# A change to a kernel

A Trainium2 kernel in raw Bass. Each change is traced through the code before it is run; then its result is given, and at the end why.

## The inputs

From the reference program:

~~~python
D_MODEL = 1024
BATCH = 1
SEQ = 512
DEPTH = 2
GRID_W = 64
CTX_LEN = 256
HEAD_DIM = 64
ROPE_THETA = 10000.0
EPS = 1e-6
Q_BLOCK = 128
A_Q_HEADS = 8
A_KV_HEADS = 2
A_WIDTH = A_Q_HEADS * HEAD_DIM
A_KV_WIDTH = A_KV_HEADS * HEAD_DIM
B_WIDTH = D_MODEL // 2
B_WINDOWS = (2, 4, 8, 16)
B_GROUPS = len(B_WINDOWS)
B_GROUP_W = B_WIDTH // B_GROUPS
EVEN_IN = A_WIDTH + 2 * A_KV_WIDTH + B_WIDTH
EVEN_MIX = A_WIDTH + B_WIDTH
C_Q_HEADS = 16
C_KV_HEADS = 4
C_WIDTH = C_Q_HEADS * HEAD_DIM
C_KV_WIDTH = C_KV_HEADS * HEAD_DIM
ODD_IN = C_WIDTH + 2 * C_KV_WIDTH
WINDOW = 128
N_SIDE = WINDOW // Q_BLOCK
BAND_BLOCKS = 2 * N_SIDE + 1
BAND_LEN = BAND_BLOCKS * Q_BLOCK
FFN_HIDDEN = int(math.ceil(8 * D_MODEL / 3 / 256)) * 256
N_EVEN = (DEPTH + 1) // 2
N_ODD = DEPTH // 2
NORM_EPS = 1e-6
A_HEADS = 8
A_NOPE = 64
A_ROPE = 32
A_KV_RANK = 128
A_V_DIM = 64
A_SCALE = (A_NOPE + A_ROPE) ** -0.5
IDX_HEADS = 8
IDX_DIM = 64
TOPK_MAX = 256
B_HEADS = 4
B_QK_DIM = 64
C_HEADS = 16
def setup_inputs(seed=0):
    out = dict(first_inputs(seed))
    for name, value in second_inputs(seed + 1).items():
        if name != "x":
            out[name + "_2"] = value
    return out
def setup_inputs(seed=0):
    import zlib
    import numpy as np
    out = dict(_drawn_inputs(seed))
    spreads = {}
    factors = {'g_pre_mix': 2.685,
     'we_q_gain': 8.0,
     'we_k_gain': 8.0,
     'wo_sink': 64.0,
     'norm_mix_2': 6.447,
     'norm_ffn_2': 6.014,
     'norm_final_2': 8.096,
     'ev_kv_gain_2': 8.0,
     'ev_lambda_2': 7.579,
     'ev_subln_2': 8.0,
     'od_cmp_pe_2': 4.639}
    for name, (base, spread) in spreads.items():
        noise = np.random.default_rng([zlib.crc32(name.encode()), seed]).standard_normal(out[name].shape)
        drawn = base * np.exp(spread * noise) if base else spread * noise
        out[name] = __import__('jax').numpy.asarray(drawn.astype(out[name].dtype))
    for name, factor in factors.items():
        out[name] = (out[name] * factor).astype(out[name].dtype)
    return out
~~~

## The kernel

This version passes the check below. Parts that the changes do not touch are left out, as marked.

~~~python
import math
from contextlib import ExitStack, contextmanager
import numpy as np
import concourse.bass as bass
from concourse import mybir
F32 = mybir.dt.float32
F32R = mybir.dt.float32r
BF16 = mybir.dt.bfloat16
ALU = mybir.AluOpType
ACT = mybir.ActivationFunctionType
AX = mybir.AxisListType
P = 128
D = 1024
DC = D // P
SEQ = 512
CTX = 256
TOK = SEQ + CTX
# ... lines 18 to 29 left out
X_ONLY = [(0, SEQ)]
X_CTX = [(0, SEQ), (SEQ, TOK)]
FFN_CHUNKS = [(0, 8), (8, 16), (16, 22)]
# ... lines 33 to 40 left out
    def __init__(self, eng, sem):
        self.eng, self.sem, self.n, self.i, self.per, self.base = eng, sem, 0, None, 0, 0
# ... lines 43 to 48 left out
    def link(self, ins):
        self.eng.wait_ge(self.sem, self.mark(ins))
# ... lines 51 to 65 left out
        self.sems = {}
# ... lines 67 to 90 left out
    def at(self, name, shape, dt, offset):
        return self.nc.alloc_sbuf_tensor_at(name, shape, dt, offset=self.base0 + offset)
# ... lines 93 to 95 left out
    def __init__(self, kit):
        self.kit = kit
        self.prev = self.next = None
        kit.stages.append(self)
    def sync(self, sp):
        pass
    def tensor(self, pe):
        pass
    def vector(self, dve, chain):
        pass
    def scalar(self, act, chain):
        pass
    def gpsimd(self, pool, chain):
        pass
# ... lines 110 to 117 left out
    def gpsimd(self, pool, chain):
        k = self.kit
        ahead = {"w_lo_ready": 2, "slab_mm": 2, "psum_free0": 1, "psum_free1": 1, "o_free": 2}
        for name in k.counted:
            pool.sem_inc(k.sems[name], 1 + ahead.get(name, 0))
class Pre:
    def __init__(self, kit, cols, shift, groups, hi, lo, twice=False):
        self.kit, self.cols, self.shift, self.groups, self.hi, self.lo, self.twice = kit, cols, shift, groups, hi, lo, twice
        self.T = groups[-1][1]
        self.shift_at = (SEQ, TOK + 2) if twice else (self.T,)
        self.b = {n: kit.reserve(n, c) for n, c in (("pre_hi", DC), ("pre_lo", DC), ("mean_ready", 1), ("r_ready", 1))}
# ... lines 129 to 139 left out
            dve.wait_ge(self.kit.sems["pre_hi"], self.b["pre_hi"] + 1)
            for at in self.shift_at:
                dve.tensor_tensor(self.lo[:, :, at:at + 2], src if n == 2 else src.to_broadcast([P, DC, 2]), self.hi[:, :, at:at + 2].bitcast(F32), ALU.subtract)
    def columns(self, t0, t1):
        return slice(t0 + 2, t1 + 2) if self.twice and t0 >= SEQ else slice(t0, t1)
    def act_hi(self, act, c, m=None):
        k = self.kit
        at = slice(c, c + 1) if isinstance(c, int) else bass.ds(c, 1)
        for j, (t0, t1) in enumerate(self.groups):
            ins = act.activation(self.hi[:, at, self.columns(t0, t1)], k.x[:, at, t0:t1], ACT.Identity, bias=0.0, scale=self.cols[:, j, at])
        ins.then_inc(k.sems["pre_hi"], 1)
    def dve_lo(self, dve, c):
        k = self.kit
        at = slice(c, c + 1) if isinstance(c, int) else bass.ds(c, 1)
        dve.wait_ge(k.sems["pre_hi"], c + (self.b["pre_hi"] + 1))
        for j, (t0, t1) in enumerate(self.groups):
            ins = dve.scalar_tensor_tensor(self.lo[:, at, self.columns(t0, t1)], k.x[:, at, t0:t1], self.cols[:, j, at], self.hi[:, at, self.columns(t0, t1)].bitcast(F32), ALU.mult, ALU.subtract)
        ins.then_inc(k.sems["pre_lo"], 1)
    def act_factor(self, act, chain):
        k, T = self.kit, self.T
        act.wait_ge(k.sems["mean_ready"], self.b["mean_ready"] + 1)
        inverse_root(act, chain, k, k.n_r[:, :T], flat(k.ps[:, 4:6])[:, :T]).then_inc(k.sems["r_ready"], 1)
class Modulation(Stage):
    TILES = 16
# ... lines 164 to 170 left out
        self.pre = Pre(kit, kit.scale_mix[:, 0], kit.shift_mix[:, 0], X_CTX, kit.h_hi, kit.h_lo)
    def sync(self, sp):
        k = self.kit
        def chunk(c):
            sp.dma_start(k.mod_ring[:, c], self.w[c]).then_inc(k.sems[f"mod_in{c}"], 16)
        for dst, src in self.cols_in:
            sp.dma_start(dst, src).then_inc(k.sems["cols_in"], 16)
        chunk(0)
        for dst, src in self.x_in:
# ... lines 180 to 182 left out
        for dst, src in self.consts_in:
# ... lines 184 to 187 left out
        for dst, src in self.rest_in:
# ... lines 189 to 195 left out
    def gpsimd(self, pool, chain):
        k = self.kit
        pool.memset(k.silu_c[:], 0.0).then_inc(k.sems["silu_0"], 1)
        self.next.first_low(pool)
# ... lines 200 to 250 left out
        modulated(k, dve, 0, "scale_mix", (0, 1)).then_inc(k.sems["mod_done"], 1)
# ... lines 252 to 256 left out
    part = ("shift_mix", "scale_mix", "gate_mix", "shift_ffn", "scale_ffn", "gate_ffn").index(name)
    gain = (None, 0, 1, None, 2, 3)[part]
    dst = (k.shift_mix, k.scale_mix, k.gate_mix, k.shift_ffn, k.scale_ffn, k.gate_ffn)[part]
# ... lines 260 to 269 left out
    def __init__(self, kit, w, first, count, per, groups, parts, gated=False):
        self.kit, self.w, self.first, self.per, self.groups, self.parts = kit, w, first, per, groups, parts
        self.turns, self.ops = count // per, per * len(groups)
        self.double = not gated
        self.b_done = kit.reserve("mrow_done", self.turns)
# ... lines 275 to 283 left out
        act.wait_ge(k.sems["mrow_done"], self.b_done + (m if not self.double else max(m - 1, 0) if isinstance(m, int) else m - 1))
# ... lines 285 to 300 left out
        dve.sem_inc(k.sems["mrow_done"], 1)
    def finish(self, dve, chain):
        k = self.kit
        at = slice(self.first, self.first + self.turns * self.per)
# ... lines 305 to 307 left out
        for l, name, groups in self.parts:
# ... lines 309 to 319 left out
def means(pe, k, bank, squares, T, start=True, stop=True):
    for g, (t0, t1) in enumerate(((0, SEQ), (SEQ, T))[:1 + (T > SEQ)]):
        ins = pe.matmul(k.ps[:, bank + g, 0:t1 - t0], k.ones[:], squares[:, t0:t1], start=start, stop=stop, skip_group_check=True)
    return ins
def inverse_root(act, chain, k, out, mean):
    chain.link(act.activation(out, mean, ACT.Ln, bias=k.eps[:, 0:1]))
    return act.activation(out, out, ACT.Exp, scale=-0.5)
class Gate(Stage):
    def __init__(self, kit, groups, cols, norm_cols, shift, hi, lo, twice=False):
        super().__init__(kit)
        self.groups, self.cols, self.T = groups, cols, groups[-1][1]
        kit.stages[-2].feed(self)
        self.b = {n: kit.reserve(n, c) for n, c in (("y_mean", 1), ("y_rstd", 1), ("gate_t", DC), ("gate_x", DC), ("sq_ready", DC), ("sq_used", DC - 1))}
        self.pre = Pre(kit, norm_cols, shift, groups, hi, lo, twice)
    def pe_squares(self, pe, c):
        k = self.kit
        pe.wait_ge(k.sems["sq_ready"], self.b["sq_ready"] + c + 1)
        means(pe, k, 4, k.n_sq[:, c % 2], self.T, c == 0, c == DC - 1).then_inc(k.sems["sq_used"] if c < DC - 1 else k.sems["mean_ready"], 1)
    def scalar(self, act, chain):
        k, T, b = self.kit, self.T, self.b
        act.wait_ge(k.sems["y_mean"], b["y_mean"] + 1)
        r = flat(k.ps[:, 6:8])[:, :T]
        inverse_root(act, chain, k, r, r).then_inc(k.sems["y_rstd"], 1)
        self.pre.act_shift(act, chain)
        for c in range(DC):
            act.wait_ge(k.sems["gate_x"], b["gate_x"] + c + 1)
# ... lines 346 to 348 left out
                act.wait_ge(k.sems["sq_used"], b["sq_used"] + c - 1)
            act.activation(k.n_sq[:, c % 2, :T], k.x[:, c, :T], ACT.Square, scale=D ** -0.5).then_inc(k.sems["sq_ready"], 1)
# ... lines 351 to 354 left out
        k, T, b = self.kit, self.T, self.b
        r = flat(k.ps[:, 6:8])
        dve.wait_ge(k.sems["y_rstd"], b["y_rstd"] + 1)
# ... lines 358 to 360 left out
            ins.then_inc(k.sems["gate_t"], 1)
# ... lines 362 to 365 left out
            dve.wait_ge(k.sems["gate_t"], b["gate_t"] + c + 1)
            dve.tensor_tensor(k.x[:, c, :T], k.x[:, c, :T], k.n_t[:, c % 2, :T], ALU.add).then_inc(k.sems["gate_x"], 1)
        self.pre.dve_lo(dve, DC - 1)
class Norm(Stage):
    def __init__(self, kit, src, cols, dst):
        super().__init__(kit)
        self.src, self.cols, self.dst, self.T = src, cols, dst, SEQ
        kit.stages[-2].feed(self)
        self.b = {n: kit.reserve(n, 1) for n in ("y_mean", "y_rstd")}
    def scalar(self, act, chain):
        k, r = self.kit, flat(self.kit.ps[:, 6:8])[:, :self.T]
        act.wait_ge(k.sems["y_mean"], self.b["y_mean"] + 1)
        inverse_root(act, chain, k, r, r).then_inc(k.sems["y_rstd"], 1)
    def vector(self, dve, chain):
        k, b, T = self.kit, self.b, self.T
        r = flat(k.ps[:, 6:8])
        dve.wait_ge(k.sems["y_rstd"], b["y_rstd"] + 1)
        for c in range(DC):
            dve.scalar_tensor_tensor(self.dst[:, c], self.src[:, c, 0:T], self.cols[:, 0, c:c + 1], r[:, 0:T], ALU.mult, ALU.mult)
class Linear(Stage):
    def __init__(self, kit, w, hi, lo, groups, mode, dst=None, segs=None, rows=None, norm=None, post=None, tiles=None, close=False, latent=()):
        super().__init__(kit)
        self.rows, self.norm, self.post = rows, norm, post
        self.step = 1 if close else 2
        self.few_rows = rows is not None and mode != "gated" and rows.turns < w.shape[0]
        self.order, self.beside, self.latent, self.to = tiles, None, latent, None
        self.feeds = False
        self.w, self.hi, self.lo, self.mode, self.dst = w, hi, lo, mode, dst
        self.tokens = groups
        self.M, self.KT, self.T = w.shape[0], w.shape[2] // P, groups[-1][1]
        self.shifted = norm is not None and norm.shift is not None
        self.halves = self.shifted and self.T == SEQ
        self.groups = [(0, SEQ // 2), (SEQ // 2, SEQ + 2)] if self.halves else ([(0, SEQ), (SEQ + 2, TOK + 4)] if norm.twice else [(0, SEQ), (SEQ, TOK + 2)]) if self.shifted else groups
        self.segs = segs or [(0, self.M, 1.0)]
        M = self.M
# ... lines 401 to 404 left out
        self.b_mm = kit.reserve("slab_mm", M)
# ... lines 406 to 416 left out
        self.beside = beside
        self.b_out = self.kit.reserve("tile_out", self.M)
    def main(self, s):
        k = self.kit
        return k.ps[:, 2 * s:2 * s + 2, 0:SEQ // 2] if self.halves else flat(k.ps[:, self.step * s:self.step * s + self.step])[:, :self.T]
    def like(self, ap):
        return ap[:, :self.T].rearrange("p (a b) -> p a b", a=2) if self.halves else ap[:, :self.T]
    def columns(self, m):
        return [(0, SEQ // 2), (SEQ // 2, SEQ + 2)] if m in self.latent else self.groups
    def shift_sums(self, s):
        return self.kit.ps[:, 2 * s + 1, SEQ // 2:SEQ // 2 + 2]
    def feed(self, to=None):
        self.feeds, self.to = True, to
        self.b_out, self.b_sq, self.b_sum = (self.kit.reserve(n, self.M - int(n == "sq_used" and to is not None)) for n in ("tile_out", "sq_ready", "sq_used"))
    def square(self, act, m, e):
        k, T = self.kit, self.T
        act.activation(k.f_sq[:, e % 2, :T].unsqueeze(1), self.tile(m), ACT.Square, scale=D ** -0.5).then_inc(k.sems["sq_ready"], 1)
    def tile(self, m):
        m = self.order[m] if self.order else m
        return self.dst[:, bass.ds(m, 1) if not isinstance(m, int) else slice(m, m + 1), :self.T]
    def slot(self, e):
        return (self.n0 + e) % 2
    def slabs(self, eng, body, m0=0, m1=None):
# ... lines 440 to 465 left out
    def high(self, act, m, i, e):
        k, s = self.kit, self.slot(e)
        act.wait_ge(k.sems[f"raw_in{s}"], self.turn(i, e) * 16 + 16)
        act.wait_ge(k.sems["slab_mm"], m + (self.b_mm - 1))
        act.activation(k.w_hi[:, s, 0:self.KT * P], k.w_raw[:, s, 0:self.KT * P], ACT.Copy).then_inc(k.sems["w_hi_ready"], 1)
# ... lines 471 to 473 left out
    def empty(self, eng, scale, m, e, last=False):
# ... lines 475 to 478 left out
        if self.norm:
            r = k.n_r[:, :T].unsqueeze(1)
            if self.latent and m in self.latent:
                tokens, two = X_ONLY, lambda ap: ap.rearrange("p (a b) -> p a b", a=2)
# ... lines 483 to 486 left out
            if self.shifted:
# ... lines 488 to 492 left out
                if self.beside:
                    ins.then_inc(k.sems["tile_out"], 1)
            elif self.beside:
                ins.then_inc(k.sems["tile_out"], 1)
                eng.wait_ge(k.sems["tile_out"], m + (self.b_out + 1))
                eng.sem_inc(k.sems[f"psum_free{s}"], 1)
            else:
                ins.then_inc(k.sems[f"psum_free{s}"], 1)
# ... lines 501 to 507 left out
        if not self.feeds:
            ins.then_inc(k.sems[f"psum_free{s}"], 1)
            return
        ins.then_inc(k.sems["tile_out"], 1)
        eng.wait_ge(k.sems["tile_out"], m + (self.b_out + 1))
        eng.sem_inc(k.sems[f"psum_free{s}"], 1)
# ... lines 514 to 517 left out
        eng.wait_ge(k.sems["sq_ready"], m + (self.b_sq + 1))
        eng.tensor_tensor(k.n_acc[:, :T], k.n_acc[:, :T], k.f_sq[:, e % 2, :T], ALU.add).then_inc(k.sems["sq_used"], 1)
        eng.wait_ge(k.sems["sq_used"], m + (self.b_sum + 1))
    def scalar(self, act, chain):
# ... lines 522 to 529 left out
        elif self.feeds:
            def split(m, e):
                act.wait_ge(k.sems["tile_out"], m + (self.b_out + 1))
# ... lines 533 to 543 left out
            for e in range(2):
# ... lines 545 to 547 left out
                if self.next:
                    self.next.high(act, e, 0, e)
                if isinstance(self.to, Gate) and e == 0:
                    self.to.next.high(act, 0, 0, 0)
            if self.post:
                self.post.act_factor(act, chain)
# ... lines 554 to 560 stand in the diff
                if self.beside:
                    self.beside.scalar(act, chain, m)
            self.slabs(act, body, 2)
            if self.beside:
                for m in range(self.M, self.M + 4):
# ... lines 566 to 568 left out
    def gate(self, act, chain):
# ... lines 570 to 572 left out
        def silu(p, i):
            act.wait_ge(k.sems["gate_in"], p + (self.b_gate + 1))
            for j, (t0, t1) in enumerate(self.tokens if self.shifted else [(0, T)]):
# ... lines 576 to 582 stand in the diff
                self.rows.load(act, i, i, 0)
            silu(i, i)
            self.high(act, i * 2 + 3, i, 3)
            self.high(act, i * 2 + 4, i, 4)
# ... lines 587 to 593 left out
    def low(self, pool, m, i, e):
        k, s = self.kit, self.slot(e)
        pool.wait_ge(k.sems["w_hi_ready"], m + (self.b_hi + 1))
        ins = pool.tensor_tensor(k.w_lo[:, s, 0:self.KT * P], k.w_raw[:, s, 0:self.KT * P], k.w_hi[:, s, 0:self.KT * P].bitcast(F32), ALU.subtract)
        ins.then_inc(k.sems["w_lo_ready"], 1)
    def first_low(self, pool):
        self.low(pool, 0, 0, 0)
        self.low(pool, 1, 0, 1)
    def gpsimd(self, pool, chain):
# ... lines 603 to 609 left out
        if self.beside:
            for m in range(self.M, self.M + 2):
                self.beside.gpsimd(pool, m)
        if self.next:
# ... lines 614 to 644 stand in the diff
            means(pe, k, 6, k.n_acc, self.T, stop=False)
            pe.wait_ge(k.sems["sq_ready"], self.b_sq + self.M)
            means(pe, k, 6, k.f_sq[:, (self.M - 1) % 2], self.T, start=False).then_inc(k.sems["y_mean"], 1)
    def products(self, pe):
        k = self.kit
        def tile(m, i, e, parts=None, wait=lambda part, c: None):
            s = self.slot(e)
            pe.wait_ge(k.sems["w_hi_ready"], m + (self.b_hi + 1))
            pe.wait_ge(k.sems[f"psum_free{s}"], self.turn(i, e) + 2)
            parts = parts or [(part, c) for part in range(3) for c in range(self.KT)]
            for g, (t0, t1) in enumerate(self.columns(m) if self.latent else self.groups):
                low = g > 0
                for n, (part, c) in enumerate(parts):
                    w, h = ((k.w_hi, self.hi), (k.w_hi, self.lo), (k.w_lo, self.hi))[part]
                    if part == 2 and not low:
                        pe.wait_ge(k.sems["w_lo_ready"], m + (self.b_lo + 1))
                        low = True
# ... lines 662 to 665 left out
            ins.then_inc(k.sems["slab_mm"], 1)
# ... lines 667 to 671 left out
        a, K = self.prev, self.KT
        if isinstance(a, Split):
# ... lines 674 to 678 left out
            order = [c for c in range(K) if c not in a.chunks] + a.chunks
            tile(0, 0, 0, [(part, c) for part in (0, 2, 1) for c in order], wait)
            self.slabs(pe, tile, 1)
# ... lines 682 to 687 stand in the diff
                order += [hi_in(c), (0, 0, c), (0, 2, c), (1, 0, c), (1, 2, c)]
                if isinstance(a, Gate):
                    order.append(lambda c=c: a.pe_squares(pe, c))
                order += [lo_in(c), (0, 1, c), (1, 1, c)]
# ... lines 692 to 694 left out
        if a and a.post:
            def sums():
                pe.wait_ge(k.sems["sq_used"], a.b_sum + a.M)
                means(pe, k, 4, k.n_acc, self.T).then_inc(k.sems["mean_ready"], 1)
            first, last = range(K // 2), range(K // 2, K)
            order = [x for c in first for x in (hi_in(c), (0, 0, c), (0, 2, c), lo_in(c), (0, 1, c))]
# ... lines 701 to 706 left out
        if a and a.mode == "gated":
            made = lambda n: (lambda: pe.wait_ge(k.sems["act_ready"], a.b_act + n))
            order = [made(K - 1)] + [(0, part, c) for part in range(3) for c in range(K - 1)]
# ... lines 710 to 715 left out
    def vector(self, dve, chain):
        k, T = self.kit, self.T
        if self.norm:
            dve.wait_ge(k.sems["r_ready"], self.norm.b["r_ready"] + 1)
        if self.mode == "gated":
            r = self.like(k.n_r)
            gate, up = self.slot(0), self.slot(1)
            tokens = self.tokens if self.shifted else [(0, T)]
            with chain.loop(self.M // 2, 4 + (2 if self.shifted else 0)) as p:
                dve.wait_ge(k.sems["slab_mm"], p * 2 + (self.b_mm + 1))
# ... lines 726 to 728 left out
                dve.sem_inc(k.sems[f"psum_free{gate}"], 1)
                dve.sem_inc(k.sems["gate_in"], 1)
                dve.wait_ge(k.sems["slab_mm"], p * 2 + (self.b_mm + 2))
                if self.shifted:
                    chain.mark(dve.tensor_copy(k.b_col[:, 1, :], self.shift_sums(up)))
                    chain.link(dve.tensor_tensor(self.like(k.f_t), self.main(up), r, ALU.mult))
                    dve.sem_inc(k.sems[f"psum_free{up}"], 1)
# ... lines 736 to 739 left out
                else:
                    chain.link(dve.tensor_tensor(self.like(k.f_t), self.main(up), r, ALU.mult))
                    dve.sem_inc(k.sems[f"psum_free{up}"], 1)
# ... lines 743 to 747 left out
                dve.tensor_tensor(k.act_lo[:, at, :T], k.f_t[:, :T].unsqueeze(1), k.act_hi[:, at, :T].bitcast(F32), ALU.subtract).then_inc(k.sems["act_ready"], 1)
# ... lines 749 to 755 left out
        for m0, m1, scale in self.segs:
# ... lines 757 to 771 left out
            self.slabs(dve, body, m0, m1)
        if self.beside:
            for m in range(self.M, self.M + 2):
# ... lines 775 to 780 stand in the diff
        self.t, self.m0, self.n, self.rot, self.table = t, m0, m1 - m0, rot, table
        self.hi, self.lo, self.lo0, self.T = hi, lo, lo0, T
        self.b_mm = kit.reserve("rot_mm", self.n)
# ... lines 784 to 787 left out
    def turns(self, eng, body, chain=None, per=0):
# ... lines 789 to 795 left out
    def at(self, m, first=None):
        first = self.m0 if first is None else first
        return bass.ds(m + first, 1) if not isinstance(m, int) else slice(first + m, first + m + 1)
# ... lines 799 to 807 left out
    def gpsimd(self, pool, chain):
        k = self.kit
        def body(m, e):
            self.before(pool, "rot_sum", self.b_a, m, 2)
            pool.tensor_tensor(k.rot_c[:, e % 2, :].unsqueeze(1), self.t[:, self.at(m), 0:SEQ], self.table[:, 0, :].unsqueeze(1), ALU.mult).then_inc(k.sems["rot_cos"], 1)
        self.turns(pool, body)
    def scalar(self, act, chain):
# ... lines 815 to 817 left out
        def body(m, e):
# ... lines 819 to 822 left out
            act.activation(self.hi[:, self.at(m), 0:T], k.rot_q[:, e % 2, 0:T].unsqueeze(1), ACT.Copy).then_inc(k.sems["rot_hi"], 1)
        self.turns(act, body, chain if T > SEQ else None, 1)
    def vector(self, dve, chain):
        k, T = self.kit, self.T
        def low(m, e):
            dve.wait_ge(k.sems["rot_hi"], m + (self.b_h + 1))
            dve.tensor_tensor(self.lo[:, self.at(m, self.lo0), 0:T], k.rot_q[:, e % 2, 0:T].unsqueeze(1), self.hi[:, self.at(m), 0:T].bitcast(F32),
                              ALU.subtract).then_inc(k.sems["rot_done"], 1)
        def body(m, e):
            dve.wait_ge(k.sems["rot_mm"], m + (self.b_mm + 1))
# ... lines 833 to 835 left out
            if self.lo is None:
                dve.tensor_tensor(self.t[:, self.at(m), 0:SEQ], k.rot_s[:].unsqueeze(1), k.rot_c[:, e % 2, :].unsqueeze(1), ALU.add).then_inc(k.sems["rot_sum"], 1)
# ... lines 838 to 865 left out
    def at(self, s):
        for n, tile in enumerate(self.tiles):
            if tile["slab"] == s:
                return n
        return None
    def count(self, name, n):
        return self.kit.sems[name], self.b[name] + n
# ... lines 873 to 929 left out
    def __init__(self, kit, linear, rot, table, rot_c, tiles, first_v, v_tok):
        super().__init__(kit, linear, rot, table, rot_c, tiles)
        self.first_v, self.v_tok = first_v, v_tok
        self.b_turned, self.b_tok = kit.reserve("v_turned", 4), kit.reserve("v_tok_in", 4)
# ... lines 934 to 1177 left out
    def gpsimd(self, pool, m):
        pass
    def vector(self, dve, chain, m):
        pass
# ... lines 1182 to 1200 left out
    def count(self, name, n):
        return self.kit.sems[name], self.b[name] + n
    def rest(self):
        return self.kit.sems["rest_in"], 16 * len(self.first.rest_in)
    def tile(self, n):
        return self.linear.tile(n)[:, 0, :]
    def at(self, n):
        return self.linear.order[n]
# ... lines 1209 to 1342 left out
    def tile(self, m):
        return self.linear.tile(m)[:, 0, :]
# ... lines 1345 to 1424 left out
    def gpsimd(self, pool, m):
        if m == 2:
            pool.wait_ge(self.kit.sems["side_in"], self.loaded)
        super().gpsimd(pool, m)
# ... lines 1429 to 1742 left out
    def count(self, name, n):
        return self.kit.sems[name], self.b[name] + n
    def slot(self, p):
        return self.kit.ps[:, 2 * (p % 2):2 * (p % 2) + 2, 0:(p % QT + 1) * P]
# ... lines 1747 to 1855 left out
    def __init__(self, kit, jobs):
        super().__init__(kit)
        self.jobs = jobs
    def scalar(self, act, chain):
        for dst, hi, lo in self.jobs:
            for a, b in ((0, 0), (1, 1), (0, 1)):
                act.activation(dst[64 * b:64 * b + 64, a, 0, :], hi[64 * a:64 * a + 64], ACT.Copy)
    def vector(self, dve, chain):
        for dst, hi, lo in self.jobs:
            for a, b in ((0, 0), (1, 1), (0, 1)):
                dve.tensor_copy(dst[64 * b:64 * b + 64, a, 1, :], lo[64 * a:64 * a + 64])
    def gpsimd(self, pool, chain):
        for dst, hi, lo in self.jobs:
            for part, src in enumerate((hi, lo)):
                pool.tensor_copy(dst[0:64, 1, part, :], src[64:128])
# ... lines 1871 to 1878 left out
    def scalar(self, act, chain):
        for dst, src in self.loads:
            act.dma_start(dst, src).then_inc(self.kit.sems["side_in"], 16)
        if self.wait:
            act.wait_ge(self.kit.sems["side_in"], self.b + 16 * len(self.loads))
class Scale(Stage):
    def __init__(self, kit, steps):
        super().__init__(kit)
        self.steps = steps
    def vector(self, dve, chain):
        self.steps(dve, chain)
# ... lines 1890 to 1959 left out
def window_means(k, u, loads):
    def part(pool, chain, g, n):
# ... lines 1962 to 1970 left out
        src, step, at = 0, 1, 0
        while step < w:
# ... lines 1973 to 1975 left out
            src, step, at = dst, step * 2, at + 1
# ... lines 1977 to 1980 left out
class Split(Stage):
# ... lines 1982 to 1998 left out
    def gpsimd(self, pool, chain):
        if self.next:
            self.next.first_low(pool)
    def vector(self, dve, chain):
        k, S = self.kit, self.kit.sems
        for n, (src, hi, lo) in enumerate(self.tiles):
            dve.wait_ge(S["split_hi"], self.b + n + 1)
            dve.tensor_tensor(lo, k.split_t[:, n % 2, :] if self.in_place else src, hi.bitcast(F32), ALU.subtract).then_inc(S["split_lo"], 1)
class Store(Stage):
    def __init__(self, kit, out, src):
        super().__init__(kit)
        self.out, self.src = out, src
        kit.sem("stored")
    def scalar(self, act, chain):
        act.dma_start(self.out, self.src).then_inc(self.kit.sems["stored"], 16)
        act.wait_ge(self.kit.sems["stored"], 16)
class Step(Stage):
    def __init__(self, kit, act_part):
        super().__init__(kit)
        self.act_part = act_part
    def scalar(self, act, chain):
        self.act_part(act, chain)
def memory(kit):
    H, A, Y, TMP, W, C = 24576, 73984, 123136, 147712, 160000, 184576
# ... lines 2023 to 2036 left out
    k.n_acc = at("n_acc", [P, TOK], F32, TMP + 6144)
    k.w_raw = at("w_raw", [P, 2, KMAX * P], F32, W)
    k.w_hi = at("w_hi", [P, 2, KMAX * P], F32R, W + 8192)
    k.w_lo = at("w_lo", [P, 2, KMAX * P], F32R, W + 16384)
# ... lines 2041 to 2048 stand in the diff
    k.pt6 = at("pt6", [P, 2, 2, 6, 256], F32, H + 6144)
# ... lines 2050 to 2148 left out
def split_out(k, h, chunk, cols, scale=None):
    T, (h_hi, h_lo) = cols, h
    s = scale if scale is not None else 1.0
    def high(act, psum):
        return act.activation(h_hi[:, chunk, T[0]:T[1]], psum, ACT.Copy, scale=s)
    def low(dve, psum):
        hi = h_hi[:, chunk, T[0]:T[1]].bitcast(F32)
        if scale is None:
            return dve.tensor_tensor(h_lo[:, chunk, T[0]:T[1]], psum, hi, ALU.subtract)
        return dve.scalar_tensor_tensor(h_lo[:, chunk, T[0]:T[1]], psum, scale, hi, ALU.mult, ALU.subtract)
    return high, low
def plan(k, d):
# ... lines 2161 to 2165 left out
    rest = [
        (k.c_x[:], d["c_x"]), (k.c_c[:], d["c_c"]), (k.masks_f[:], d["masks"]),
        (k.gains2[:], d["gains2"]), (k.table[:, 0], d["table_axial"]), (k.rot_a[:], d["rot_a"]), (k.rot_b[:], d["rot_b"]),
        (k.block2[:], d["block2"]), (k.cmp_valid[:], d["cmp_valid"]),
        (k.qk_gain[:, 0:2], d["qk_gain"]), (k.pool_scale[:], d["pool_scale"]), (k.sink[:], d["sink"]),
        (k.kv_gain[:], d["kv_gain"]), (k.subln[:, 0:1], d["subln"]), (k.lam[:], d["lam"]), (k.pe[:], d["pe"]), (k.w2[:], d["w2"])]
# ... lines 2172 to 2183 stand in the diff
        return [(a, 2 * n + i, i, True) for i in range(2) for a in range(2)]
    def queries(hi, lo, tile, lo_tile, col0=0, width=256):
        def of(j, n):
            c = slice(col0 + width * n, col0 + width * n + width)
            return hi[:, ds(j, tile), c], lo[:, ds(j, lo_tile), c]
# ... lines 2189 to 2196 left out
    def pair_pv(v, terms, pt, units):
        def pv(pe, o, j, n):
            made = [lambda i=i, a=a: pe.matmul(o[64 * a:64 * a + 64, 256 + i * P:256 + (i + 1) * P],
# ... lines 2200 to 2216 left out
    def v_batches(src, dst, tiles, col):
        made = []
# ... lines 2219 to 2240 left out
    def pool_job(g):
        def mms(pe, ps):
            for i, (t0, t1) in enumerate(X_CTX):
                yield pe.matmul(ps[:, i, 0:t1 - t0], k.w_pool[:, g, :], k.mean[:, g, t0:t1], start=True, stop=True)
        high, low = split_out(k, (k.h_hi, k.h_lo), 4 + g, (0, TOK), k.pool_scale[:, g:g + 1])
# ... lines 2246 to 2258 stand in the diff
                 + [{"slab": 2 + m, "hi": k.qkv_hi[:, m, 0:SEQ], "lo": k.lo_1[:, m, :]} for m in range(8)], 10, k.v_tok)
    near = lambda qi: list(range(max(0, qi - 1), min(QT - 1, qi + 1) + 1))
# ... lines 2261 to 2285 left out
               None, no_marks, times_spread(lambda j, n, grp=grp: k.o_t1[:, ds(j, 4 * grp), 256 * n:256 * n + 256]), k.pt6, spread=True, sink=sinks,
               queries=queries(k.qkv_hi, k.lo_1, 4 * grp, 4 * grp), meanwhile=second_keys if grp == 0 else None)
    Load(k, [(k.table[:, 0], d["table64"]), (k.table[:, 1], d["table32"])], wait=False)
    latent_in = k.side_in
    Split(k, [(k.o_t1[:, m, :], *in_h(m, SEQ)) for m in range(8)], chunks=range(8))
    Linear(k, d["wo_out"], k.h_hi, k.h_lo, X_ONLY, "copy", k.y)
    g = Gate(k, X_ONLY, k.gate_mix[:, 1], k.scale_ffn[:, 1], k.shift_ffn[:, 1, 0:1], k.h_hi, k.h_lo)
    ffn(1, X_ONLY, (k.h_hi, k.h_lo), g.pre)
    g = Gate(k, X_ONLY, k.gate_ffn[:, 1], k.gains2[:, 0], None, *k.ha)
    ev_in = Linear(k, d["ev_in"], *k.ha, X_ONLY, "copy", k.qkv2,
                   [(0, 1, HD ** -0.5), (1, 2, 8 ** -0.5), (2, 7, 1.0), (7, 8, A_SCALE), (8, 18, 1.0), (18, 22, HD ** -0.5), (22, 26, 1.0)], norm=g.pre, tiles=EV_TILES, close=True)
    small_rope = {"rot": k.rot_a[:], "table": k.table[:, 1]}
    LatentBeside(k, ev_in, k.rot_b[:], k.table[:, 0], k.rot_c2,
                 [{"slab": s} for s in (0, 2, 3, 4, 5)] + [{"slab": s, **small_rope} for s in (7, 12, 13)]
# ... lines 2300 to 2320 left out
    def latent_out(dve, o, b):
        first = 4 + 4 * turns2[b // 2][0] + 2 * turns2[b // 2][1]
# ... lines 2323 to 2351 left out
    pre = Pre(k, k.gains2[:, 2], None, X_ONLY, *k.hb)
# ... lines 2353 to 2367 left out
    def gated(dve, chain, rinv, probs, turn, qi):
        kind, grp, j = turns3[turn]
        first = (8 * grp + j) * 3 + kind + 1
# ... lines 2371 to 2390 left out
    pre = Pre(k, k.gains2[:, 3], None, X_ONLY, *k.hb)
# ... lines 2392 to 2395 left out
def uv_job(k, c, w_in):
# ... lines 2397 to 2401 left out
    high, low = split_out(k, k.ha, c, (0, SEQ))
    return mms, lambda dve, chain, ps: low(dve, ps[:, 0, :]), lambda act, ps: high(act, ps[:, 0, :])
def build(nc, d):
    with ExitStack() as ctx:
# ... lines 2406 to 2422 left out
        def _(sp):
# ... lines 2424 to 2426 left out
        def _(pe):
# ... lines 2428 to 2431 left out
        def _(act):
# ... lines 2433 to 2437 left out
        def _(dve):
# ... lines 2439 to 2443 left out
        def _(pool):
# ... lines 2445 to 2448 left out
def slabs(w, cols=None, rows=None):
# ... lines 2450 to 2455 left out
def columns(v):
    v = v.reshape(v.shape[:-1] + (v.shape[-1] // P, P))
    return np.ascontiguousarray(np.moveaxis(v, -1, 0))
# ... lines 2459 to 2569 left out
~~~

## The check

Each version is built for the chip and then run in the instruction-level simulator with its race detector on. The run must end, and the outputs must be finite and agree with the reference within bounds. A version can fail by a data race, a semaphore race, a deadlock, NaN or inf, wrong values, a read of memory that it has not written, or a refusal by the build. The simulator fills memory that was never written with NaN and refuses most reads of bytes that still belong to an earlier tile.

## Change 1, to the kernel above

~~~diff
--- before.py
+++ after.py
@@ -554,7 +554,7 @@
             return
         else:
             def body(m, i, e):
-                if not (isinstance(self.prev, Gate) and isinstance(m, int) and m == 2):
+                if not (isinstance(self.prev, (Gate, SecondPart)) and isinstance(m, int) and m == 2):
                     self.high(act, m, i, e)
                 if rows:
                     rows.load(act, m, i + 1, e)
@@ -576,7 +576,7 @@
                 ins = act.activation(k.f_s[:, t0:t1], k.f_s[:, t0:t1], ACT.Silu, bias=k.b_col[:, 0, j:j + 1] if self.shifted else 0.0)
             chain.link(ins)
             act.sem_inc(k.sems["silu_ready"], 1)
-        if not isinstance(self.prev, Gate):
+        if not isinstance(self.prev, (Gate, SecondPart)):
             self.high(act, 2, 0, 2)
         with chain.loop(pairs - 2, 1) as i:
             if self.rows:
@@ -614,31 +614,42 @@
             self.next.first_low(pool)
         if isinstance(self.to, Gate):
             self.to.next.first_low(pool)
-    def two(self, pe, order):
-        k, left, begun, low = self.kit, [sum(1 for x in order if isinstance(x, tuple) and x[0] == e) for e in range(2)], set(), set()
-        for step in order:
+    def two(self, pe, order, groups=None):
+        k, begun, low = self.kit, set(), set()
+        one_bank = groups is not None and len(self.groups) == 1
+        groups = groups or self.groups
+        steps = [x if not isinstance(x, tuple) or len(x) == 4 else [x + (g,) for g in range(len(groups))] for x in order]
+        steps = [y for x in steps for y in (x if isinstance(x, list) else [x])]
+        left = {}
+        for x in steps:
+            if isinstance(x, tuple):
+                for key in (x[0], (x[0], x[3])):
+                    left[key] = left.get(key, 0) + 1
+        for step in steps:
             if not isinstance(step, tuple):
                 step()
                 continue
-            e, part, c = step
-            s = self.slot(e)
+            e, part, c, g = step
+            s, (t0, t1) = self.slot(e), groups[g]
             if e not in begun:
                 pe.wait_ge(k.sems["w_hi_ready"], e + (self.b_hi + 1))
                 pe.wait_ge(k.sems[f"psum_free{s}"], self.turn(0, e) + 2)
+                begun.add(e)
             if part == 2 and e not in low:
                 pe.wait_ge(k.sems["w_lo_ready"], e + (self.b_lo + 1))
                 low.add(e)
-            left[e] -= 1
+            for key in (e, (e, g)):
+                left[key] -= 1
             w, h = ((k.w_hi, self.hi), (k.w_hi, self.lo), (k.w_lo, self.hi))[part]
-            for g, (t0, t1) in enumerate(self.groups):
-                ins = pe.matmul(k.ps[:, self.step * s + g, 0:t1 - t0], w[:, s, c * P:(c + 1) * P], h[:, c, t0:t1], start=(e not in begun), stop=(left[e] == 0))
-            begun.add(e)
+            out = k.ps[:, self.step * s, t0:t1] if one_bank else k.ps[:, self.step * s + g, 0:t1 - t0]
+            ins = pe.matmul(out, w[:, s, c * P:(c + 1) * P], h[:, c, t0:t1], start=((e, g) not in begun), stop=(left[e, g] == 0))
+            begun.add((e, g))
             if left[e] == 0:
                 ins.then_inc(k.sems["slab_mm"], 1)
     def tensor(self, pe):
         k = self.kit
         self.products(pe)
-        if self.to:
+        if self.to and not isinstance(self.to, SecondPart):
             pe.wait_ge(k.sems["sq_used"], self.b_sum + self.M - 1)
             if self.rows:
                 pe.wait_ge(k.sems["mrow_done"], self.rows.b_done + self.rows.turns)
@@ -682,6 +693,22 @@
             return
         hi_in = lambda c: (lambda: pe.wait_ge(k.sems["pre_hi"], self.norm.b["pre_hi"] + c + 1))
         lo_in = lambda c: (lambda: pe.wait_ge(k.sems["pre_lo"], self.norm.b["pre_lo"] + c + 1))
+        if isinstance(a, SecondPart):
+            order = []
+            for p in range(2):
+                for c in range(K):
+                    at = p * DC + c
+                    order += [hi_in(at), (0, 0, c, p), (0, 2, c, p), (1, 0, c, p), (1, 2, c, p)]
+                    if p == 1:
+                        order.append(lambda c=c: a.pe_squares(pe, 1, c))
+                    order += [lo_in(at), (0, 1, c, p), (1, 1, c, p)]
+                    if p == 0 and c == 1:
+                        order.append(lambda: a.pe_sums(pe, 1))
+                    if p == 0 and c >= DC - a.LAG - 1:
+                        order.append(lambda c=c: a.pe_squares(pe, 0, c))
+            self.two(pe, order, self.groups if len(self.groups) == 2 else [(0, SEQ // 2), (SEQ // 2, SEQ)])
+            self.slabs(pe, tile, 2)
+            return
         if isinstance(a, (Modulation, Gate)):
             order = []
             for c in range(K):
@@ -775,6 +802,153 @@
                 self.beside.vector(dve, chain, m)
         if self.rows and not self.few_rows:
             self.rows.finish(dve, chain)
+class HalfPre(Pre):
+    def __init__(self, kit, cols, shift, groups, hi, lo, parts, twice=False):
+        self.kit, self.cols, self.shift, self.groups, self.hi, self.lo, self.twice = kit, cols, shift, groups, hi, lo, twice
+        self.T, self.parts = groups[-1][1], parts
+        self.shift_at = (SEQ, TOK + 2) if twice else (self.T,)
+        self.b = {n: kit.reserve(n, c) for n, c in (("pre_hi", 2 * DC), ("pre_lo", 2 * DC), ("r_ready", 1))}
+    def of(self, p):
+        return (p if len(self.groups) == 2 else 0), self.parts[p]
+    def part_hi(self, act, p, c):
+        k, (j, (t0, t1)) = self.kit, self.of(p)
+        act.activation(self.hi[:, c:c + 1, self.columns(t0, t1)], k.x[:, c:c + 1, t0:t1], ACT.Identity, bias=0.0, scale=self.cols[:, j, c:c + 1]).then_inc(k.sems["pre_hi"], 1)
+    def part_lo(self, dve, p, c):
+        k, (j, (t0, t1)) = self.kit, self.of(p)
+        dve.wait_ge(k.sems["pre_hi"], self.b["pre_hi"] + p * DC + c + 1)
+        cols = self.columns(t0, t1)
+        dve.scalar_tensor_tensor(self.lo[:, c:c + 1, cols], k.x[:, c:c + 1, t0:t1], self.cols[:, j, c:c + 1], self.hi[:, c:c + 1, cols].bitcast(F32),
+                                 ALU.mult, ALU.subtract).then_inc(k.sems["pre_lo"], 1)
+    def dve_shift(self, dve):
+        if self.shift is not None:
+            dve.wait_ge(self.kit.sems["pre_hi"], self.b["pre_hi"] + DC + 1)
+        super().dve_shift(dve)
+class SecondPart(Linear):
+    LAG = 3
+    def __init__(self, kit, w, hi, lo, first, end, mode, dst, groups, cols, norm_cols, shift, next_hi, next_lo, twice=False):
+        n = first.T
+        super().__init__(kit, w, hi, lo, [(n, end)], mode, dst)
+        self.first, self.parts, self.gate_cols, self.T = first, ((0, n), (n, end)), cols, end - n
+        first.feed(self)
+        self.b_out, self.b_sq, self.b_sum = (kit.reserve(name, self.M - int(name == "sq_used")) for name in ("tile_out", "sq_ready", "sq_used"))
+        self.b = {name: kit.reserve(name, c) for name, c in (("y_mean", 2), ("y_rstd", 2), ("gate_t", 2 * DC), ("gate_x", 2 * DC), ("gate_sq", 2 * DC), ("gate_sum", 2 * DC))}
+        self.pre = HalfPre(kit, norm_cols, shift, groups, next_hi, next_lo, self.parts, twice)
+        self.beside = self.Steps(self)
+    class Steps:
+        def __init__(self, stage):
+            self.stage, self.made = stage, set()
+        def tensor(self, pe, m):
+            if m not in self.made:
+                self.made.add(m)
+                self.stage.side(pe, m)
+    def count(self, name, n):
+        return self.kit.sems[name], self.b[name] + n
+    def tile(self, m):
+        return self.dst[:, m:m + 1, self.parts[1][0]:self.parts[1][1]]
+    def factor(self, p):
+        return self.kit.ps[:, 6 + p, 0:self.parts[p][1] - self.parts[p][0]]
+    def pe_sums(self, pe, p):
+        k, of, t = self.kit, (self.first, self)[p], slice(*self.parts[p])
+        pe.wait_ge(k.sems["sq_used"], of.b_sum + of.M - 1)
+        if of.rows:
+            pe.wait_ge(k.sems["mrow_done"], of.rows.b_done + of.rows.turns)
+        pe.matmul(self.factor(p), k.ones[:], k.n_acc[:, t], start=True, stop=False, skip_group_check=True)
+        pe.wait_ge(k.sems["sq_ready"], of.b_sq + of.M)
+        pe.matmul(self.factor(p), k.ones[:], k.f_sq[:, (of.M - 1) % 2, t], start=False, stop=True, skip_group_check=True).then_inc(k.sems["y_mean"], 1)
+    def pe_squares(self, pe, p, c):
+        k, (t0, t1) = self.kit, self.parts[p]
+        pe.wait_ge(*self.count("gate_sq", p * DC + c + 1))
+        pe.matmul(k.ps[:, 4 + p, 0:t1 - t0], k.ones[:], k.n_sq[:, c % 2, t0:t1], start=(c == 0), stop=(c == DC - 1), skip_group_check=True).then_inc(k.sems["gate_sum"], 1)
+    def side(self, pe, m):
+        if m == 1:
+            self.pe_sums(pe, 0)
+        if self.LAG + 1 <= m < self.M:
+            self.pe_squares(pe, 0, m - self.LAG - 1)
+    def tensor(self, pe):
+        self.products(pe)
+    def gpsimd(self, pool, chain):
+        for m in range(2, self.M):
+            self.low(pool, m, 0, m)
+        self.next.first_low(pool)
+    def scalar(self, act, chain):
+        k, S = self.kit, self.kit.sems
+        def root(p):
+            act.wait_ge(*self.count("y_mean", p + 1))
+            inverse_root(act, chain, k, self.factor(p), self.factor(p)).then_inc(S["y_rstd"], 1)
+        def square(p, c):
+            t0, t1 = self.parts[p]
+            if p * DC + c >= 2:
+                act.wait_ge(*self.count("gate_sum", p * DC + c - 1))
+            act.activation(k.n_sq[:, c % 2, t0:t1], k.x[:, c, t0:t1], ACT.Square, scale=D ** -0.5).then_inc(S["gate_sq"], 1)
+        def chunk(p, c):
+            act.wait_ge(*self.count("gate_x", p * DC + c + 1))
+            self.pre.part_hi(act, p, c)
+            square(p, c)
+        def norm(p):
+            t0, t1 = self.parts[p]
+            act.wait_ge(*self.count("gate_sum", (p + 1) * DC))
+            return inverse_root(act, chain, k, k.n_r[:, t0:t1], k.ps[:, 4 + p, 0:t1 - t0])
+        for m in range(self.M):
+            t0, t1 = self.parts[1]
+            act.wait_ge(S["tile_out"], self.b_out + m + 1)
+            act.activation(k.f_sq[:, m % 2, t0:t1].unsqueeze(1), self.tile(m), ACT.Square, scale=D ** -0.5).then_inc(S["sq_ready"], 1)
+            if m + 2 < self.M:
+                self.high(act, m + 2, (m + 2) // 2, m % 2)
+            else:
+                e = m + 2 - self.M
+                self.next.high(act, e, 0, e)
+            if m == self.LAG - 1:
+                root(0)
+            if m >= self.LAG:
+                chunk(0, m - self.LAG)
+        chunk(0, DC - self.LAG)
+        root(1)
+        for c in range(DC - self.LAG + 1, DC):
+            chunk(0, c)
+        self.pre.act_shift(act, chain)
+        for c in range(DC - 1):
+            chunk(1, c)
+        norm(0)
+        act.wait_ge(*self.count("gate_x", 2 * DC))
+        square(1, DC - 1)
+        self.pre.part_hi(act, 1, DC - 1)
+        norm(1).then_inc(S["r_ready"], 1)
+        self.next.high(act, 2, 0, 2)
+    def vector(self, dve, chain):
+        k, S = self.kit, self.kit.sems
+        t0, t1 = self.parts[1]
+        chain.link(dve.memset(k.n_acc[:, t0:t1], 0.0))
+        def chunk(p, c):
+            (j, (a, b)), at = self.pre.of(p), p * DC + c
+            if c == 0:
+                dve.wait_ge(*self.count("y_rstd", p + 1))
+            dve.scalar_tensor_tensor(k.n_t[:, c % 2, a:b], k.y[:, c, a:b], self.gate_cols[:, j, c:c + 1], self.factor(p), ALU.mult, ALU.mult).then_inc(S["gate_t"], 1)
+            if p == 1 and c == 1:
+                self.pre.dve_shift(dve)
+            if at >= 1:
+                self.pre.part_lo(dve, (at - 1) // DC, (at - 1) % DC)
+            dve.wait_ge(*self.count("gate_t", at + 1))
+            dve.tensor_tensor(k.x[:, c, a:b], k.x[:, c, a:b], k.n_t[:, c % 2, a:b], ALU.add).then_inc(S["gate_x"], 1)
+        for m in range(self.M):
+            s = self.slot(m % 2)
+            dve.wait_ge(S["slab_mm"], self.b_mm + m + 1)
+            dst, src = self.tile(m), self.main(s).unsqueeze(1)
+            ins = dve.tensor_tensor(dst, src, dst, ALU.add) if self.mode == "add" else dve.tensor_copy(dst, src)
+            ins.then_inc(S["tile_out"], 1)
+            dve.wait_ge(S["tile_out"], self.b_out + m + 1)
+            dve.sem_inc(S[f"psum_free{s}"], 1)
+            if m >= self.LAG:
+                chunk(0, m - self.LAG)
+            if m < self.M - 1:
+                if m >= 1:
+                    dve.wait_ge(S["sq_used"], self.b_sum + m)
+                dve.wait_ge(S["sq_ready"], self.b_sq + m + 1)
+                dve.tensor_tensor(k.n_acc[:, t0:t1], k.n_acc[:, t0:t1], k.f_sq[:, m % 2, t0:t1], ALU.add).then_inc(S["sq_used"], 1)
+        for c in range(DC - self.LAG, DC):
+            chunk(0, c)
+        for c in range(DC):
+            chunk(1, c)
+        self.pre.part_lo(dve, 1, DC - 1)
 class Rope(Stage):
     def __init__(self, kit, t, m0, m1, rot, table, hi=None, lo=None, lo0=0, T=SEQ):
         super().__init__(kit)
@@ -2041,8 +2215,8 @@
     k.final = at("final", [P, DC, SEQ], F32, Y)
     k.mod_ring = at("mod_ring", [P, DC, Modulation.TILES * P], F32, H)
     k.x_sq = at("x_sq", [P, 2, TOK], F32, Y)
-    k.n_sq = at("n_sq", [P, 2, TOK], F32, A)
-    k.n_t = at("n_t", [P, 2, TOK], F32, A + 6144)
+    k.n_sq = at("n_sq", [P, 2, TOK], F32, A + 18432)
+    k.n_t = at("n_t", [P, 2, TOK], F32, A + 43008)
     k.qkv, k.qkv_hi = at("qkv", [P, 12, TOK], F32, A), at("qkv_hi", [P, 12, TOK], F32R, A)
     k.qkv2, k.qkv2_hi = at("qkv2", [P, 26, SEQ], F32, A), at("qkv2_hi", [P, 26, SEQ], F32R, A)
     k.probs = at("probs", [P, 2, TOK], F32, H)
@@ -2172,12 +2346,17 @@
     first = Modulation(k, d["w_mod"], [(k.c_cols[:], d["c_cols"])], [(k.x[:, :, 0:SEQ], d["x"]), (k.x[:, :, SEQ:TOK], d["ctx"])], consts, rest, (k.masks[:], k.masks_f[:]))
     def rows(first, count, per, groups, parts, gated=False):
         return ModRows(k, d["w_mod_rows"], first, count, per, groups, parts, gated)
-    def ffn(l, groups, h, norm, beside={}, post=None):
+    def halved(w, hi, lo, n, end, mode, groups, *gate, rows=None, twice=False):
+        first = Linear(k, w, hi, lo, [(0, n)], mode, k.y, rows=rows)
+        return SecondPart(k, w, hi, lo, first, end, mode, k.y, groups, *gate, twice=twice)
+    def ffn(l, groups, h, norm, beside={}, post=None, halves=None):
         for c, (c0, c1) in enumerate(FFN_CHUNKS):
             Linear(k, d[f"ffn_in{l}_{c}"], *h, groups, "gated", norm=norm, rows=rows(*beside["in", c], gated=True) if ("in", c) in beside else None)
             out_rows = rows(*beside["out", c]) if ("out", c) in beside else None
             if l >= 2:
                 Linear(k, d[f"ffn_out{l}_{c}"], k.act_hi, k.act_lo, groups, "add", k.x, post=post if c == len(FFN_CHUNKS) - 1 else None)
+            elif halves and c == len(FFN_CHUNKS) - 1:
+                return halves(d[f"ffn_out{l}_{c}"])
             else:
                 Linear(k, d[f"ffn_out{l}_{c}"], k.act_hi, k.act_lo, groups, "copy" if c == 0 else "add", k.y, rows=out_rows)
     def four(n):
@@ -2246,13 +2425,13 @@
         return (mms, lambda dve, chain, ps: low(dve, flat(ps)[:, 0:TOK]), lambda act, ps: high(act, flat(ps)[:, 0:TOK]))
     Products(k, [pool_job(g) for g in range(4)])
     Split(k, [(o0[:, m, :], *in_h(m, TOK)) for m in range(4)], chunks=range(4))
-    Linear(k, d["we_out"], k.h_hi, k.h_lo, X_CTX, "copy", k.y, rows=rows(32, 8, 2, (0, 1), [(0, "scale_ffn", (0, 1))]))
-    g = Gate(k, X_CTX, k.gate_mix[:, 0], k.scale_ffn[:, 0], k.shift_ffn[:, 0], k.h_hi, k.h_lo)
-    ffn(0, X_CTX, (k.h_hi, k.h_lo), g.pre, {("in", 0): (40, 16, 2, (0, 1), [(0, "gate_ffn", (0, 1)), (1, "shift_mix", (0, 1))]),
+    g = halved(d["we_out"], k.h_hi, k.h_lo, SEQ, TOK, "copy", X_CTX, k.gate_mix[:, 0], k.scale_ffn[:, 0], k.shift_ffn[:, 0], k.h_hi, k.h_lo,
+               rows=rows(32, 8, 1, (0, 1), [(0, "scale_ffn", (0, 1))]))
+    g = ffn(0, X_CTX, (k.h_hi, k.h_lo), g.pre, {("in", 0): (40, 16, 2, (0, 1), [(0, "gate_ffn", (0, 1)), (1, "shift_mix", (0, 1))]),
                         ("out", 0): (56, 16, 2, (0, 1), [(1, "scale_mix", (0, 1)), (1, "gate_mix", (0,))]),
                         ("in", 1): (72, 16, 2, (0,), [(1, "shift_ffn", (0,)), (1, "scale_ffn", (0,))]),
-                        ("out", 1): (88, 8, 1, (0,), [(1, "gate_ffn", (0,))])})
-    g = Gate(k, X_CTX, k.gate_ffn[:, 0], k.scale_mix[:, 1], k.shift_mix[:, 1], k.h_hi, k.h_lo, twice=True)
+                        ("out", 1): (88, 8, 1, (0,), [(1, "gate_ffn", (0,))])},
+            halves=lambda w: halved(w, k.act_hi, k.act_lo, SEQ, TOK, "add", X_CTX, k.gate_ffn[:, 0], k.scale_mix[:, 1], k.shift_mix[:, 1], k.h_hi, k.h_lo, twice=True))
     wo_in = Linear(k, d["wo_in"], k.h_hi, k.h_lo, X_CTX, "copy", k.qkv, [(0, 2, HD ** -0.5), (2, 12, 1.0)], norm=g.pre, tiles=WO_TILES, latent=range(2, 10))
     WindowBeside(k, wo_in, k.rot_a[:], k.table[:, 0], k.rot_c1,
                  [{"slab": m, "hi": k.hi_k1[:, m, :], "lo": k.lo_k1[:, m, :]} for m in range(2)]
~~~

### Trace

1. Hunks in order.
   - ACT skips `high(…2…)` when `prev` is `SecondPart` (copy body and gated).
   - `two` works per group (`start`/`stop` by `(e, g)`; banks `step*s+g`). `tensor` skips `means` when `to` is `SecondPart`.
   - `products` gains a two-pass order.
   - New `HalfPre` and `SecondPart`: PSUM banks 4 to 7; semaphores `gate_sq`, `gate_sum`; `y_mean`/`y_rstd` 2 each; `gate_t`/`gate_x`/`pre_hi`/`pre_lo` 16 each.
   - `n_sq` moves to A+18432, `n_t` to A+43008.
   - `ffn` gains `halves`. `we_out` and the last `ffn_out0` become 512 plus 256 tokens. `we_out` rows become `per` 1.

2. Memory move. `n_sq` takes 2·768·4 = 6144 bytes, A+18432 to A+24576. `n_t` takes A+43008 to A+49152, which ends at Y (73984+49152 = 123136). Do they hit live `act_hi`/`act_lo` in the last FFN chunk? The chunk has 6 slabs: 6·3072 = 18432. If the left-out allocations are eight slabs each at A and A+24576, the live parts end at exactly A+18432 and A+43008. The new addresses fit that layout exactly. At `we_out` the operands are `h_hi`/`h_lo`, and tile 0 of the first half waits for the Split chunks, so older data in A is finished. For the later Gate into `k.ha`, `ev_in` reads `ha` while `qkv2` is written from A upwards over all of A, so `ha` cannot lie in A. Closed as far as printed.

3. `two` for old callers. A 3-tuple expands to every group, and a callable stays one step. `left` holds both `e` and `(e, g)` keys, and `slab_mm` is incremented when `left[e]` is 0, on the last matmul of all groups. Does `start` of g=1 clear g=0? With two groups the outputs are banks 2s and 2s+1, and the Trainium skill's PSUM page limits a first-matmul clear to the bank containing the output. The `one_bank` form would share a bank, but both new successors (`ffn_in0_0` and `wo_in`) have two groups. Closed.

4. Operand ranges of pass p. For the FFN, groups are (0,512) and (512,770); `part_hi(1,c)` fills 512:768, and the shift columns are 768:770. For `wo_in`, groups are (0,512) and (514,772); `columns` moves part 1 to 514:770, with shifts at 512 and 770. Are shift columns written before p=1 is read? ACT issues `act_shift` before `chunk(1, 0)`, so `pre_hi` at base+9 follows them. `HalfPre.dve_shift` waits for `DC + 1` = 9 and stands before `part_lo(1,0)`, and PE waits `pre_lo` 9 before the first p=1 low product. ACT and DVE queues are strict FIFO by the Trainium skill. Closed.

5. In-place `h_hi` at `we_out`: source and next operand coincide. While `SecondPart` multiplies `h[:, c, 512:768]`, ACT writes `h_hi[:, c, 0:512]`, read only by the first half, whose tiles ACT has already seen through `tile_out`. Part 1 is written from `chunk(1, 0)`, which waits `gate_x` 9; DVE gives that after all eight `slab_mm` waits. Closed.

6. Weights. ACT at trip m calls `high(m+2)`, waiting `slab_mm` base+m+1, which means tile m is finished; `tile_out` of m already implies it. At m=6 and 7 it calls `next.high` 0 and 1, whose waits are tiles 6 and 7 of this stage. `next.high(act, 2, 0, 2)` at the end waits for next tile 0, and both successors skip their own copy of slab 2. Pool does `low` for 2 to 7, then `first_low`; slabs 0 and 1 come from the first half's `next.first_low`. Each is made once.

7. Sums. `n_acc` 512:768 is zeroed with `chain.link`; the first half uses 0:512. For m=0..6 DVE adds after `sq_ready`. `f_sq` slot reuse: ACT square at m=2 waits `tile_out` 3, and DVE issued that after waiting `sq_used` 1 in trip 1. At m=7, trip 6 waited `sq_used` 6, covering add 5. The last square is taken by `pe_sums` from slot 1 after `sq_ready` 8. Counts are 7 and 8, as reserved.

8. Deadlock, main loop. PE `side(1)` needs only the first half's sums and its `mrow_done`. ACT m=2 makes `root(0)`; DVE m=3 begins `chunk(0,0)`; ACT m=3 gives `gate_sq` 1; PE `side(4)` consumes it. At DVE m=7, `chunk(0,4)` runs `part_lo(0,3)`, which waits `pre_hi` 4 from ACT trip 6. ACT trip 6's square 3 needs `gate_sum` 2, from `side(5)`. Sides 4 to 7 give `gate_sum` 4. The call site of `beside.tensor` is left out; a call either just before or just after tile m meets these waits.

9. Tail. ACT `chunk(0,5)` needs `gate_sum` 4: present. `root(1)` needs `pe_sums(1)`, placed after c=1 in the next stage, which needs `pre_lo` 2 and next slabs 0 and 1: present. ACT `chunk(0,6)` needs `gate_sum` 5: PE c=4 needs `pre_lo` 5, from DVE `chunk(0,5)`. `chunk(1,0)` needs `gate_x` 9 and `gate_sum` 7: PE c=6 needs `pre_lo` 7, from DVE `chunk(0,7)`. `chunk(1,1)` needs `gate_sum` 8: PE c=7 needs `pre_lo` 8, from DVE `chunk(1,0)`, whose `part_lo` needs `pre_hi` 8, issued before that chunk's square. DVE `chunk(1,1)` waits `pre_hi` 9, given after `gate_x` 9. The last `square(1,7)` needs `gate_sum` 14, from PE c=5, with `pre_lo` 13 from `chunk(1,5)`. `norm(1)` needs 16; PE c=7 needs `pre_hi` 16, issued just before it. No cycle.

10. `n_sq` and `n_t` reuse. Square `at` waits `gate_sum` at−1, so the square two earlier has been read. `n_t` slots are used by DVE alone, with `gate_t` waited between write and read. `part_lo` reads `x` after `pre_hi`, which follows `gate_x` of that chunk.

11. PSUM banks. ACT's `root(1)` writes bank 7 while DVE reads bank 6. ACT's `norm(0)` reads bank 4 after `gate_sum` 8 while PE writes bank 5. Product tiles use banks 0 to 3. `pe_sums(0)` waits `mrow_done` before using bank 6, and squares into bank 4 come later. On `"add"` DVE has one PSUM input and the SBUF `dst`; legal. No collision is seen.

12. Rows. `per` 1 gives 8 turns, so `few_rows` becomes 8 < 8, false, and `rows.finish` runs at the end of the first half's vector. `scale_ffn` is first read by ACT `part_hi` after `gate_x` 1, issued later on DVE. The row loads on the feeding ACT path are left out and cannot be checked.

13. `n_r`: Exp of part 0 carries no increment, but `r_ready` is on the later Exp of part 1 on the same FIFO engine. DVE of the next stage waits `r_ready` before reading. `HalfPre` reserves no `mean_ready`, and nothing in the new path increments or waits on it.

14. Weighing. No fault follows from the printed lines. The riskiest access is the interleaved PE/ACT/DVE tail, with `n_sq` beside live `act_hi`; it closes by `p * DC + c >= 2` with `gate_sum`, and by six slabs ending at 18432. Residual doubt lies in the unseen `slabs`/`beside` calls and row loads. The forecast is a pass.

Verdict before the run: it passes the check (chance of passing: 75 in 100).

### Result

The version passed the check.

## Why change 1 passed

A near version deadlocked:

~~~text
DeadlockException: Deadlock detected!
simulate(): machine quiescent with 8 timeline(s) still parked — deadlock:
  Core 0: ACT waits for PE, PE waits for ACT.
  The program has branches, so an instruction said to be still to come may never run.
  Core 0: ACT is stuck at I-15245 (Activation, kernel.py:325): mean_ready (Sem127) is 3 and must be >= 7. PE I-9414 (Matmult, kernel.py:322) would add 1, but comes 503 instructions after I-8798, where PE is stuck; 1 more instruction would add to it.
[cut]
~~~

From that version to this one:

~~~diff
--- before.py
+++ after.py
@@ -805,8 +805,8 @@
 class HalfPre(Pre):
     def __init__(self, kit, cols, shift, groups, hi, lo, parts, twice=False):
-        super().__init__(kit, cols, shift, groups, hi, lo, twice)
-        self.parts = parts
-        for n in ("pre_hi", "pre_lo"):
-            kit.reserve(n, DC)
+        self.kit, self.cols, self.shift, self.groups, self.hi, self.lo, self.twice = kit, cols, shift, groups, hi, lo, twice
+        self.T, self.parts = groups[-1][1], parts
+        self.shift_at = (SEQ, TOK + 2) if twice else (self.T,)
+        self.b = {n: kit.reserve(n, c) for n, c in (("pre_hi", 2 * DC), ("pre_lo", 2 * DC), ("r_ready", 1))}
     def of(self, p):
         return (p if len(self.groups) == 2 else 0), self.parts[p]
@@ -2468,7 +2468,8 @@
     latent_in = k.side_in
     Split(k, [(k.o_t1[:, m, :], *in_h(m, SEQ)) for m in range(8)], chunks=range(8))
-    g = halved(d["wo_out"], k.h_hi, k.h_lo, SEQ // 2, SEQ, "copy", X_ONLY, k.gate_mix[:, 1], k.scale_ffn[:, 1], k.shift_ffn[:, 1, 0:1], k.h_hi, k.h_lo)
-    g = ffn(1, X_ONLY, (k.h_hi, k.h_lo), g.pre,
-            halves=lambda w: halved(w, k.act_hi, k.act_lo, SEQ // 2, SEQ, "add", X_ONLY, k.gate_ffn[:, 1], k.gains2[:, 0], None, *k.ha))
+    Linear(k, d["wo_out"], k.h_hi, k.h_lo, X_ONLY, "copy", k.y)
+    g = Gate(k, X_ONLY, k.gate_mix[:, 1], k.scale_ffn[:, 1], k.shift_ffn[:, 1, 0:1], k.h_hi, k.h_lo)
+    ffn(1, X_ONLY, (k.h_hi, k.h_lo), g.pre)
+    g = Gate(k, X_ONLY, k.gate_ffn[:, 1], k.gains2[:, 0], None, *k.ha)
     ev_in = Linear(k, d["ev_in"], *k.ha, X_ONLY, "copy", k.qkv2,
                    [(0, 1, HD ** -0.5), (1, 2, 8 ** -0.5), (2, 7, 1.0), (7, 8, A_SCALE), (8, 18, 1.0), (18, 22, HD ** -0.5), (22, 26, 1.0)], norm=g.pre, tiles=EV_TILES, close=True)
~~~

The place where this change could most easily break is the shared counting of `mean_ready`. A stage's waits are offset by what earlier stages reserved, so every reservation of a semaphore that later stages wait on must be matched by increments. The new path never uses that semaphore: `SecondPart.pe_squares` increments `gate_sum`, and `norm(p)` waits on it. `HalfPre.__init__` therefore reserves only `pre_hi`, `pre_lo` and `r_ready`.

The near version called `super().__init__`, and `Pre` reserves `("mean_ready", 1)`. It built four halved stages, two in each of layers 0 and 1, so four counts were reserved that nothing would add. The message shows `mean_ready` at 3 where 7 is needed, short by exactly four. The stuck Activation stands in `inverse_root`; likely it is `act_factor` of the later `Pre` with `k.gains2[:, 2]`, since no `Gate` stands in the printed plan of that version. PE waits for ACT, and its next increment stands 503 instructions further on. The rule comes from the code, and the count confirms it.

With the old constructor and only the two halved stages of layer 0, later waits would still be two too high (not run).

The rest of the tail holds by `gate_sum`: square `at` waits for `at - 1`, so its `n_sq` slot has been read, and PE's squares are interleaved so that no wait closes a cycle.

On a chip. No chip run of this version is shown, and a pass in the simulator leaves that open.

The trace in hindsight. Step 13 decided it: it states that `HalfPre` reserves no `mean_ready` and that nothing in the new path increments or waits on it, which is the near version's fault. It gave this as a brief fact and did not say that an unmatched reservation would stall later stages. Steps 8 and 9 closed the other deadlock risk with counts that hold on recount. Step 2 assumed the left-out places of `act_hi` and `act_lo`, step 8 the left-out call of `beside.tensor`, and step 12 left the row loads open. The pass settles these for the simulator.

To carry over. When a subclass replaces how a stage signals, compare each semaphore count its constructors reserve with the increments it really makes, since an unmatched reservation raises the waits of later stages.
